# A change to a kernel

A Trainium2 kernel in raw Bass. Each change is traced through the code before it is run; then its result is given, and at the end why.

## The inputs

From the reference program:

~~~python
D_MODEL = 1024
BATCH = 1
SEQ = 512
DEPTH = 1
HEAD_DIM = 64
MIX_WIDTH = D_MODEL
ATTN_WIDTH = MIX_WIDTH // 2
ATTN_Q_HEADS = ATTN_WIDTH // HEAD_DIM
ATTN_KV_HEADS = 2
KV_WIDTH = ATTN_KV_HEADS * HEAD_DIM
WINDOW = 128
ATTN_BLOCK = 128
RWKV_WIDTH = MIX_WIDTH // 4
RWKV_HEADS = RWKV_WIDTH // HEAD_DIM
DECAY_LORA = 64
ICLR_LORA = 64
RWKV_LN_EPS = 64e-5
GLA_VAL_WIDTH = MIX_WIDTH // 4
GLA_HEADS = 4
GLA_VAL_DIM = GLA_VAL_WIDTH // GLA_HEADS
GLA_KEY_WIDTH = GLA_VAL_WIDTH // 2
GLA_KEY_DIM = GLA_KEY_WIDTH // GLA_HEADS
GLA_GATE_LORA = 16
GLA_GATE_NORMALIZER = 16.0
GLA_CHUNK = 64
IN_SPLITS = (ATTN_WIDTH, KV_WIDTH, KV_WIDTH, ATTN_WIDTH,
             3 * RWKV_WIDTH, RWKV_WIDTH,
             GLA_KEY_WIDTH, GLA_KEY_WIDTH, GLA_VAL_WIDTH, GLA_VAL_WIDTH)
IN_WIDTH = 2 * ATTN_WIDTH + 2 * KV_WIDTH + 4 * RWKV_WIDTH + 2 * GLA_KEY_WIDTH + 2 * GLA_VAL_WIDTH
NORM_EPS = 1e-6
DEPTH_2 = 2
N_META = 16
BLOCK_Q = 128
ROPE_THETA = 10000.0
RMS_EPS = 1e-6
def setup_inputs(seed=0):
    out = dict(first_inputs(seed))
    for name, value in second_inputs(seed + 1).items():
        if name != "x":
            out[name + "_2"] = value
    return out
def setup_inputs(seed=0):
    import zlib
    import numpy as np
    out = dict(_drawn_inputs(seed))
    spreads = {}
    factors = {'attn_sinks': 4.357,
     'rwkv_mu_w': 8.0,
     'rwkv_a0': 4.001,
     'rwkv_k_k': 5.165,
     'rwkv_k_a': 2.887,
     'rwkv_ln_w': 3.394,
     'rwkv_ln_b': 4.687,
     'gla_gk_b': 3.448,
     'gla_norm_w': 3.373,
     'da_lambda_q1_2': 8.0,
     'da_subln_2': 3.265,
     'dsa_norm_2': 4.327,
     'dsa_idx_k_norm_2': 5.623,
     'ffn_norm_2': 2.877,
     'ffn_conv_b_2': 2.923}
    for name, (base, spread) in spreads.items():
        noise = np.random.default_rng([zlib.crc32(name.encode()), seed]).standard_normal(out[name].shape)
        drawn = base * np.exp(spread * noise) if base else spread * noise
        out[name] = __import__('jax').numpy.asarray(drawn.astype(out[name].dtype))
    for name, factor in factors.items():
        out[name] = (out[name] * factor).astype(out[name].dtype)
    return out
~~~

## The kernel

This version passes the check below. Parts that the changes do not touch are left out, as marked.

~~~python
import math
from contextlib import ExitStack
import numpy as np
from concourse import mybir
P = 128
D = 1024
KT = D // P
T1 = 512
META = 16
T2 = T1 + META
HALF = T2 // 2
KEEP = META - 4
# ... lines 13 to 17 left out
RAW = 4
SPLIT = 2
# ... lines 20 to 36 left out
N_OUT = 8
N_DA = 24
# ... lines 39 to 45 left out
S_DA = S_OUT1 + N_OUT
# ... lines 47 to 54 left out
def build(nc, ins, out_t):
# ... lines 56 to 62 left out
    def sb(name, shape, dt=F32):
        return ctx.enter_context(nc.sbuf_tensor(name, shape, dt))
    def sem(name):
        return ctx.enter_context(nc.semaphore(name))
    class Steps:
        def __init__(self, eng, counter):
            self.eng, self.counter, self.n = eng, counter, 0
        def did(self, ins):
            ins.then_inc(self.counter, 1)
            self.n += 1
            return ins
        def settle(self):
            self.eng.wait_ge(self.counter, self.n)
        def link(self, ins):
            self.did(ins)
            self.settle()
# ... lines 79 to 82 left out
    ones = sb("ones", [P, P])
# ... lines 84 to 86 left out
    rs = sb("rs", [P, T2])
# ... lines 88 to 90 left out
    stat2 = sb("stat2", [P, 8])
# ... lines 92 to 100 left out
    hn_raw = first.enter_context(nc.sbuf_tensor("hn_raw", [P, KT * (T2 + 1)], F32))
    hn1 = hn_raw[:, 0:KT * T2].rearrange("p (k t) -> p k t", k=KT)
# ... lines 103 to 180 left out
    cr.at = max(cr.at, g_end)
# ... lines 182 to 205 left out
    rmask = first.enter_context(nc.sbuf_tensor("rmask", [P, 5 * 64], F32))
    lvlmask = first.enter_context(nc.sbuf_tensor("lvlmask", [P, 6, 64], F32))
    glamask = first.enter_context(nc.sbuf_tensor("glamask", [P, 7, T1 // 2], U8))
    diagmask = first.enter_context(nc.sbuf_tensor("diagmask", [P, P], U8))
    gblock = first.enter_context(nc.sbuf_tensor("gblock", [P, 256], F32))
    reset64 = first.enter_context(nc.sbuf_tensor("reset64", [P, T1], F32))
    reset128 = first.enter_context(nc.sbuf_tensor("reset128", [P, T1], F32))
    first.close()
    rounded = ExitStack()
    class Overlay:
        def __init__(self):
            self.at = 0
        def take(self, name, at, dims):
            if at > self.at:
                rounded.enter_context(nc.sbuf_tensor("ahead_of_" + name, [P, at - self.at], F32))
            self.at = at + int(np.prod(dims))
            return rounded.enter_context(nc.sbuf_tensor(name, [P, *dims], F32R))
# ... lines 223 to 228 left out
    rounded.close()
    ARENA2 = 29376
    raw = sb("raw", [P, RAW, KT * P])
    w_hi = sb("w_hi", [P, SPLIT, KT * P], F32R)
    w_lo = sb("w_lo", [P, SPLIT, KT * P], F32R)
    hn_hi = sb("hn_hi", [P, KT, T2], F32R)
    hn_lo = sb("hn_lo", [P, KT, T2], F32R)
    sq = sb("sq", [P, 2, T2])
    second = ExitStack()
    arena2 = second.enter_context(nc.sbuf_tensor("arena2", [P, ARENA2], F32))
    cb = Carve(arena2, ARENA2)
    cosT = cb.take(T2)
    sinT = cb.take(T2)
    kz = cb.take(8, T2)
# ... lines 243 to 248 stand in the diff
    prob_buf = cb.take(4, 2, T2)
    prob_flat = prob_buf.rearrange("p a b t -> p (a b) t")
    ki2 = prob_flat[:, 3, :]
    sel = prob_flat[:, 4:8, :]
    assert cb.at <= ARENA2 - 8 * 2 * T2 - 5 * 1024
    cb.at = ARENA2 - 8 * 2 * T2 - 5 * 1024
    vtok = cb.take(5, 1024)
    qz = cb.take(8, 2, T2)
# ... lines 257 to 273 left out
    second.close()
    heads_out = ExitStack()
    heads_out.enter_context(nc.sbuf_tensor("ahead_of_o_lo", [P, 2 * T2], F32))
    o_lo = heads_out.enter_context(nc.sbuf_tensor("o_lo", [P, KT, T2], F32R))
# ... lines 278 to 283 stand in the diff
    a_lo = third.enter_context(nc.sbuf_tensor("a_lo", [P, FT, T2], F32R))
    u_in = third.enter_context(nc.sbuf_tensor("u_in", [P, 4, T2 + 2], F32))
    u_c = third.enter_context(nc.sbuf_tensor("u_c", [P, 4, T2], F32))
    third.close()
# ... lines 288 to 296 left out
    raw_loaded = [sem(f"raw_loaded{r}") for r in range(RAW)]
    names = """once_dve once_pe once_act r_sums r_pointwise r_inputs r_norm_pe r_norm_dve r_norm_act slot_used params_in x_in consts_in meta_in out_stored dve_step act_step
        c_in c_silu x_in_2 cond_in ada_copied ada_cols lora_in gate_in gate_used norm_sq norm_sum norm_var norm_std hn_ready shift_diff lora_scaled
        lora_done in1_evac zeroed zero_cols
        s1_scores s1_soft s1_exp s1_prob s1_trans s1_pt s1_pv s1_out v1_trans v1_tok
        g_absz g_ln g_cum g_diff tables_in g_exp g_lvl g_score g_taken g_zero g_tr g_trc g_qk g_sc g_sd g_ops g_ost g_osq g_osum g_ovar g_ostd g_oinv g_orow g_done
                   r_prod r_masked r_tokps r_toksb
        r_n0 r_nready r_tps r_tsb r_xps x_upd r_wps r_wsb r_wtsb r_mps r_msb r_ups r_usb r_kps r_sps r_ssb r_dps r_dsb r_yps r_ysb
# ... lines 305 to 311 stand in the diff
    block = ctx.enter_context(nc.Block())
    def bank(b, n=T1):
        return psum[:, b, 0:n]
    def pair(g, parts=P):
# ... lines 316 to 324 left out
    def in_bank(item):
        return bank(item % 8 if item < ALONE else 4 + (item - ALONE) % 2)
# ... lines 327 to 343 left out
    def ring_hi(n):
        return ring_r[:, n % SPLIT, :]
    def ring_lo(n):
        return ring_r[:, SPLIT + n % SPLIT, :]
    MIX_ORDER = (0, 1, 2, 3, 6, 7, 4, 5)
    OUT_BANKS = (2, 6, 1, 5, 3, 7, 0, 4)
# ... lines 350 to 361 left out
    def y1(g):
        return y1_buf[:, g, :]
# ... lines 364 to 415 left out
    def hn_base(v):
        return KT * (v + 1)
    POOL_SLOTS = range(S_DSA + 3, S_DSAO + 2)
    def split_of(n):
        if n in POOL_SLOTS:
# ... lines 421 to 426 stand in the diff
        return prob1(0) if v == 2 else u_c[:, 0, :]
    def square(v, k):
        if k == 0:
            return square_sum(v)
        return prob1(1 + k % 2) if v == 2 else sq[:, k % 2, :]
    def tensor_block2(pe):
# ... lines 433 to 439 stand in the diff
        def both(g, w, x, j, k, first, last, parts=ALL):
            for a, (lo, hi) in enumerate(parts):
                o = psum[:, 2 * (g % 3) + a, 0:hi - lo]
                mm(o, w[0][:, j, :], x[0][:, k, lo:hi], start=first, stop=False)
                mm(o, w[0][:, j, :], x[1][:, k, lo:hi], start=False, stop=False)
                ins_ = mm(o, w[1][:, j, :], x[0][:, k, lo:hi], start=False, stop=last)
            return ins_
        def norm_sum(v, parts=ALL):
            pe.wait_ge(S["sq_used"], (KT - 1) * (v - 1))
            for a, (lo, hi) in enumerate(parts):
                last = mm(psum[:, 6 + a, 0:hi - lo], ones[:, :], square_sum(v)[:, lo:hi], start=True, stop=True)
            last.then_inc(S["norm_sum"], 1)
        def project(s0, groups, v, free, after=None, parts=ALL, between=None):
            for g in groups:
                w = slot(s0 + g)
                free(g)
                for k in range(KT):
                    if g == 0:
                        pe.wait_ge(S["hn_ready"], hn_base(v) + k + 1)
                    last = both(g, w, (hn_hi, hn_lo), k, k, k == 0, k == KT - 1, parts)
                    if k == KT - 1:
                        last.then_inc(S["slot_used"], 1)
                    if between:
                        between(g, k)
                if g == 0:
                    norm_sum(v, parts)
                if after:
                    after(g)
# ... lines 468 to 475 left out
        def dsa_attention():
            def scores(v):
# ... lines 478 to 480 left out
                if p is None:
                    for a in range(2):
                        for g in range(4):
                            last = mm(psum[32 * g:32 * g + 32, 2 * (v % 2) + a, 0:HALF], qlast[:, 4 * n + g, :],
# ... lines 485 to 599 left out
        def output_transposes(j):
            pe.wait_ge(S["hd_done"], j + 2)
            if j >= 2:
                pe.wait_ge(S["o_split"], j - 1)
# ... lines 604 to 608 left out
        def da_output():
# ... lines 610 to 617 left out
            for k in range(KT):
                pe.wait_ge(S["o_split"], k + 1)
                for g in range(2):
                    last = both(g, w[g], (o_hi, o_lo), k, k, k == 0, k == KT - 1)
                    if k == KT - 1:
                        last.then_inc(S["slot_used"], 1)
                if k + 2 < KT:
                    output_transposes(k + 2)
        def residual(s0, base, first_free, parts=ALL, first=0):
            for g in range(first, KT):
                w = slot(s0 + g)
# ... lines 629 to 632 left out
                for k in range(KT):
                    if g == 0:
                        pe.wait_ge(S["o_split"], base // 2 + k + 1)
                    last = both(g, w, (o_hi, o_lo), k, k, k == 0, k == KT - 1, parts)
                last.then_inc(S["slot_used"], 1)
        def residual_read(g, base):
            pe.wait_ge(S["res_done"], base + (7, 8, 6)[g])
        def ffn(i, v, s_up, s_down, base, up_parts=ALL, down_parts=ALL):
# ... lines 641 to 645 left out
            project(s_up, range(N_UP), v, free, parts=up_parts)
            n = s_down
            for g in range(KT):
# ... lines 649 to 652 left out
                for part in range(3):
                    w = slot(n)
                    for k in range(8 * part, min(8 * part + 8, FT)):
                        if g == 0:
                            pe.wait_ge(S["a_ready"], FT * i + k + 1)
                        last = both(g, w, (a_hi, a_lo), k % 8, k, k == 0, k == FT - 1, down_parts)
                    last.then_inc(S["slot_used"], 1)
                    n += 1
        pe.wait_ge(S["once_dve"], 1)
        mm(psum[:, 0, 0:2], ones[:, :], stat2[:, 0:2], start=True, stop=True).then_inc(S["once_pe"], 1)
        pe.wait_ge(S["once_act"], 1)
        def da_free(g):
            g -= 3
            if g < 0:
                return
            if g < 16:
                pe.wait_ge(S["rope_read"], g // 2 + 1)
            else:
                pe.wait_ge(S["v_ch"], g - 16 + 1)
# ... lines 672 to 678 stand in the diff
        pe.wait_ge(S["v_tok"], 8)
        pe.wait_ge(S["once_dve"], 2)
        da_attention()
        da_output()
        def da_o_free(g):
# ... lines 684 to 701 left out
        def index_key_sums():
            pe.wait_ge(S["once_act"], 2)
            pe.wait_ge(S["norm_var"], 5)
            for a in range(2):
                last = mm(psum[:, 6 + a, 0:HALF], ones[:, :], prob1(0)[:, a * HALF:(a + 1) * HALF], start=True, stop=True)
# ... lines 707 to 712 left out
        def index_scores(g, k):
# ... lines 714 to 723 left out
            for c in range(2):
                r = slice(64 * c, 64 * c + 64)
                last = mm(idx_bank(u, c), qi_sb[r, p, n * P:n * P + TILES[n][1]], ki2[r, META:keys(n)], start=True, stop=True)
# ... lines 727 to 734 left out
        project(S_DSA, range(N_DSA), 4, dsa_free, dsa_after, between=index_scores)
# ... lines 736 to 745 left out
        norm_sum(6, OUTPUT)
    def pool_block2(pool):
        g = nc.gpsimd
        def weight_rest(n):
            pool.wait_ge(S["w_hi_done"], n - S_SPLIT + 1)
            w = (n - S_DA) % SPLIT
            g.tensor_tensor(w_lo[:, w, :], raw[:, (n - S_DA) % RAW, :], w_hi[:, w, :].bitcast(F32), ALU.subtract).then_inc(S["w_split_p"], 1)
        def output_rests(base):
# ... lines 754 to 759 stand in the diff
        g.memset(qlast, 0.0).then_inc(S["zeroed"], 1)
        for n in POOL_SLOTS:
            weight_rest(n)
        output_rests(8)
    def weight_high(act, n):
        if n >= N_SLOTS:
            return
        if n < S_DA:
            act.wait_ge(S["slot_used"], n - SPLIT + 1 if n >= S_SPLIT + SPLIT else S_IN1)
# ... lines 769 to 784 stand in the diff
            weight_high(act, n + SPLIT)
        def norm_tile(v, k, gain):
            t = tokens(v)
            if v < 6:
                A(hn_hi[:, k, t], h[:, k, t], ACT.Identity, scale=gain(k)).then_inc(S["x_hi"], 1)
            if k >= 3:
                act.wait_ge(S["sq_used"], (KT - 1) * (v - 2) + k - 2)
            A(square(v, k)[:, t], h[:, k, t], ACT.Square).then_inc(S["norm_sq"], 1)
        def norm_root(v):
            act.wait_ge(S["norm_var"], v + 1)
            A(rs[:, tokens(v)], rs[:, tokens(v)], ACT.Sqrt).then_inc(S["norm_std"], 1)
        def residual(v, s0, parts, base, gain=None):
            for g in range(KT):
                for part in range(parts):
                    ahead(s0 + parts * g + part)
                act.wait_ge(S["res_done"], base + g + 1)
                norm_tile(v, g, gain)
        def scatter(i, p, dst):
            act.wait_ge(S["rope_done"], i + 1)
            for r in range(4):
                m = 4 * p + r
                for half, src in enumerate((rope_t(i, 0), rope_t(i, 3))):
                    at = 64 * (m % 2) + 32 * half
                    act.dma_start(dst(m)[at:at + 32], src[32 * r:32 * r + 32, :]).then_inc(scattered[i % 2], 16)
        def to_tokens(j):
            act.wait_ge(S["v_tr"], 8 + j + 1)
            A(vtok[:, 0:4, j * P:(j + 1) * P], psum[:, 6, :].rearrange("p (n m) -> p n m", n=4), ACT.Copy)
            A(vtok[0:16, 4, j * P:(j + 1) * P], psum[0:16, 7, 0:P], ACT.Copy).then_inc(S["v_tok"], 1)
        def output_high(j, base, func=ACT.Copy, **kw):
            act.wait_ge(S["hd_tr"], base + j + 1)
            A(o_hi[:, j, 0:4 * P], turned(j), func, **kw).then_inc(S["o_hi"], 1)
        def last_high(layer, func=ACT.Copy, **kw):
            act.wait_ge(S["o_last_tr"], layer + 1)
            A(o_hi[:, :, 4 * P:T2], turned_last(), func, **kw).then_inc(S["o_last_hi"], 1)
        def da_attention():
# ... lines 820 to 840 left out
            def square(hd):
                item = DA_ITEMS.index(hd)
                act.wait_ge(S["a_o"], item + 1)
                if item:
                    act.wait_ge(S["hd_sum"], item)
                if hd is None:
                    A(osq[:, 4, :], otok[:, 4, 0:P], ACT.Square).then_inc(S["hd_sq"], 1)
                else:
                    A(osq[:, 0:4, :], otok[:, 0:4, hd * P:(hd + 1) * P], ACT.Square).then_inc(S["hd_sq"], 1)
            def root(batch, a, b):
                act.wait_ge(S["hd_var"], batch + 1)
                A(oroot[:, a:b], oroot[:, a:b], ACT.Sqrt).then_inc(S["hd_std"], 1)
# ... lines 853 to 871 left out
        def dsa_attention():
# ... lines 873 to 879 left out
            def copy(v):
# ... lines 881 to 884 left out
                if p is None:
                    A(pt2[:, v % 2, 0, :], psum[:, 4, :], ACT.Copy)
                    A(pt2[0:16, v % 2, 1, 0:P], psum[0:16, 5, 0:P], ACT.Copy).then_inc(S["a_pt"], 1)
                else:
                    A(pt2[:, v % 2, :, 0:keys(n)], psum[:, 4:6, 0:keys(n)], ACT.Copy).then_inc(S["a_pt"], 1)
            def high(first, end):
                for p in range(first, end):
                    act.wait_ge(S["a_o"], outputs_done(max(DSA_UNITS.index((p, 3)), LAST_AT[1])))
                    A(o_hi[:, p, :], oT[:, p, :], ACT.Copy).then_inc(S["o_hi"], 1)
# ... lines 894 to 903 left out
        def ffn(i, v, s_up):
            t = tokens(v + 1)
            def product_high(m):
                act.wait_ge(S["prod_done"], FT * i + m + 1)
                A(a_hi[:, m, t], u_c[:, (2 * m + 1) % 4, t], ACT.Copy).then_inc(S["a_hi_done"], 1)
            for g in range(N_UP):
                ahead(s_up + g)
# ... lines 911 to 919 left out
        for k in range(KT):
            act.wait_ge(S["x1_done"], k + 1)
            norm_tile(2, k, lambda k: col("da_norm", k))
        def to_plain_q(m):
            return qs[:, m // 2, :]
# ... lines 925 to 932 stand in the diff
            ahead(S_DA + 2 * i + 1)
        scatter(7, 3, to_k)
        for g in range(16, N_DA):
            ahead(S_DA + g)
        da_attention()
        residual(3, S_DAO, 1, 0, lambda k: col("ffn_norm", k))
        act.dma_start(cosT, ins["cosT"]).then_inc(S["rope_in"], 16)
        act.dma_start(sinT, ins["sinT"]).then_inc(S["rope_in"], 16)
        ffn(0, 3, S_UP0)
        residual(4, S_DOWN0, 3, 8, lambda k: col("dsa_norm", k))
        ahead(S_DSA)
        A(halves(prob1(0)), pair(0), ACT.Square).then_inc(S["once_act"], 1)
        norm_root(4)
        ahead(S_DSA + 1)
        act.wait_ge(S["once_dve"], 4)
        A(k_inv, k_inv, ACT.Sqrt).then_inc(S["once_act"], 1)
        for g in range(2, N_DSA):
            ahead(S_DSA + g)
# ... lines 951 to 968 left out
    def weight_low(ve, n):
        ve.wait_ge(S["w_hi_done"], n - S_SPLIT + 1)
        nc.vector.tensor_tensor(ring_lo(n), ring_slot(n), ring_hi(n).bitcast(F32), ALU.subtract).then_inc(S["w_split_d"], 1)
    def vector_block2(ve, st):
        V = nc.vector
        def weight_low(n):
# ... lines 975 to 989 stand in the diff
                V.tensor_tensor(square_sum(v)[:, t], square_sum(v)[:, t], square(v, k)[:, t], ALU.add).then_inc(S["sq_used"], 1)
        def norm_scale(v, between=None):
            ve.wait_ge(S["norm_sum"], v + 1)
            r = rs[:, tokens(v)]
            if v < 5:
                V.tensor_scalar(halves(r), psum[:, 6:8, 0:HALF], 1.0 / D, EPS, ALU.mult, ALU.add).then_inc(S["norm_var"], 1)
            elif v == 5:
                V.tensor_scalar(halves(r), psum[:, 6:8, 0:HALF_K], 1.0 / D, EPS, ALU.mult, ALU.add).then_inc(S["norm_var"], 1)
            else:
                V.tensor_scalar(r, psum[:, 6, 0:T1], 1.0 / D, EPS, ALU.mult, ALU.add).then_inc(S["norm_var"], 1)
            if between is not None:
                weight_low(between)
            ve.wait_ge(S["norm_std"], v + 1)
            st.link(V.reciprocal(r, r))
        def scale_tables():
            st.did(V.tensor_tensor(cosT, cosT, rs[:, :], ALU.mult))
            st.link(V.tensor_tensor(sinT, sinT, rs[:, :], ALU.mult))
        def tables_times(f):
            st.did(V.tensor_scalar(cosT, cosT, f, None, ALU.mult))
            st.link(V.tensor_scalar(sinT, sinT, f, None, ALU.mult))
        rs2 = halves(rs[:, :])
        cos2, sin2 = halves(cosT), halves(sinT)
        def rope(i, s0, g, lows=True):
            if lows and g:
                weight_low(s0 + g + 2)
            ve.wait_ge(S["slot_used"], s0 + g + 2)
# ... lines 1016 to 1022 left out
            if lows and g:
                weight_low(s0 + g + 3)
            ve.wait_ge(S["rope_read"], i + 1)
            V.tensor_tensor(rope_t(i, 0), rope_t(i, 0), rope_t(i, 1), ALU.subtract)
            V.tensor_tensor(rope_t(i, 3), rope_t(i, 3), rope_t(i, 2), ALU.add).then_inc(S["rope_done"], 1)
        def values(s0, g0, base, lows):
# ... lines 1029 to 1032 left out
            for j in range(8):
                ve.wait_ge(S["slot_used"], s0 + g0 + j + 1)
# ... lines 1035 to 1044 left out
        def output_low(j, base, gain=None):
            ve.wait_ge(S["o_hi"], base + j + 1)
            low_half(o_lo[:, j, 0:4 * P], turned(j), o_hi[:, j, 0:4 * P], gain).then_inc(S["o_split"], 1)
        def last_low(layer, gain=None):
            ve.wait_ge(S["o_last_hi"], layer + 1)
            low_half(o_lo[:, :, 4 * P:T2], turned_last(), o_hi[:, :, 4 * P:T2], gain).then_inc(S["o_last"], 1)
# ... lines 1051 to 1189 left out
        def residual(v, s0, parts, base, gain=None):
            for g in range(KT):
                for part in range(parts):
                    n = s0 + parts * g + part
                    if part < parts - 1:
                        weight_low(n + 2)
                ve.wait_ge(S["slot_used"], n + 1)
# ... lines 1197 to 1203 left out
                weight_low(n + 2)
                norm_tile(v, g, gain)
        def ffn(i, v, s_up, s_down, base, gain=None):
            if i == 0:
                st.link(V.memset(u_in[:, :, 0:2], 0.0))
            norm_scale(v, s_up + 2)
            t = tokens(v + 1)
            taps = [slice(t.start + j, T2 + j) for j in range(3)]
            def product_rest(m):
                ve.wait_ge(S["a_hi_done"], FT * i + m + 1)
                V.tensor_tensor(a_lo[:, m, t], u_c[:, (2 * m + 1) % 4, t], a_hi[:, m, t].bitcast(F32), ALU.subtract).then_inc(S["a_ready"], 1)
            for g in range(N_UP):
                n = N_UP * i + g
                ve.wait_ge(S["slot_used"], s_up + g + 1)
                if i == 0:
                    V.tensor_tensor(halves(u_in[:, g % 4, 2:T2 + 2]), pair(g), rs2, ALU.mult).then_inc(S["u_evac"], 1)
                else:
                    V.tensor_tensor(halves(u_in[:, g % 4, KEEP + 2:T2 + 2]), kept_pair(g), halves(rs[:, KEEP:T2]), ALU.mult).then_inc(S["u_evac"], 1)
                if g == 0:
                    weight_low(s_up + 3)
                elif g > 1:
                    weight_low(s_up + g + 2)
# ... lines 1226 to 1232 left out
                if g % 2:
                    ve.wait_ge(S["silu_done"], (n + 1) // 2)
                    ve.wait_ge(S["conv_done"], n + 1)
                    V.tensor_tensor(c, u_c[:, (g - 1) % 4, t], c, ALU.mult).then_inc(S["prod_done"], 1)
                elif g:
# ... lines 1238 to 1246 stand in the diff
        scaled = st.n
        for g in range(KT + 2):
            if g < KT:
                st.did(V.scalar_tensor_tensor(out=y1(g), in0=y1(g), scalar=small[:, 16 + g:17 + g], in1=rs[:, 0:T1], op0=ALU.mult, op1=ALU.mult))
# ... lines 1251 to 1269 stand in the diff
        residual(3, S_DAO, 1, 0, lambda k: col("ffn_norm", k))
        ffn(0, 3, S_UP0, S_DOWN0, 8, lambda k: col("dsa_norm", k))
        norm_scale(4, S_DSA + 2)
        ve.wait_ge(S["rope_in"], 64)
        ve.wait_ge(S["slot_used"], S_DSA + 2)
        V.tensor_scalar(halves(k_own), pair(0), col("idx_norm", 0), None, ALU.mult)
        V.tensor_scalar(halves(k_other), pair(1), col("idx_norm", 1), col("half_sign"), ALU.mult, ALU.mult).then_inc(S["once_dve"], 1)
        st.link(V.tensor_tensor(k_rs, rs[:, :], rs[:, :], ALU.mult))
        ve.wait_ge(S["once_pe"], 2)
        st.link(V.scalar_tensor_tensor(out=halves(k_inv), in0=psum[:, 6:8, 0:HALF], scalar=1.0 / P, in1=halves(k_rs), op0=ALU.mult, op1=ALU.mult))
        V.tensor_scalar(k_inv, k_inv, EPS, None, ALU.add).then_inc(S["once_dve"], 1)
        scale_tables()
        ve.wait_ge(S["slot_used"], S_DSA + G_WI + 1)
# ... lines 1283 to 1286 left out
        st.did(V.tensor_tensor(k_rs, cosT, k_inv, ALU.mult))
        st.link(V.tensor_tensor(k_inv, sinT, k_inv, ALU.mult))
        st.did(V.tensor_tensor(k_own, k_own, k_rs, ALU.mult))
# ... lines 1290 to 1298 left out
        def index_sums(u):
# ... lines 1300 to 1310 left out
            if p == 3:
                d = sel[0:w, n - 1, n * P:n * P + w]
                st.did(V.tensor_tensor(d, d, causalf[0:w, 0:w], ALU.add))
# ... lines 1314 to 1346 left out
        for j in range(8):
            ve.wait_ge(S["slot_used"], S_DSA + G_V + j + 1)
# ... lines 1349 to 1356 left out
        for k in range(KT):
            V.scalar_tensor_tensor(out=h[:, k, META:T2], in0=h[:, k, META:T2], scalar=col("final_norm", k), in1=rs[:, META:T2], op0=ALU.mult, op1=ALU.mult).then_inc(S["final_done"], 1)
    @block.sync
    def _(sp):
# ... lines 1361 to 1367 left out
        def refill(n):
            if n < S_IN1 + RING1:
                sp.wait_ge(S["slot_used"], n - RING + 1)
            elif n < S_SPLIT + RING1:
                sp.wait_ge(S["slot_used"], n - RING1 + 1)
# ... lines 1373 to 1391 left out
        for n in range(S_IN1 + 10, S_DA):
# ... lines 1393 to 1399 left out
        def dsa_scatter(i):
            sp.wait_ge(S["rope_done"], i + 1)
            for r in range(4):
                m = 4 * ((i - 8) % 2 if i < 10 else (i - 10) % 4) + r
                dst = (qi_sb if i < 10 else qs if i < 14 else kz)[:, m // 2, :]
                for half, src in enumerate((rope_t(i, 0), rope_t(i, 3))):
                    at = 64 * (m % 2) + 32 * half
                    sp.dma_start(dst[at:at + 32], src[32 * r:32 * r + 32, :]).then_inc(scattered[i % 2], 16)
        sp.wait_ge(S["hn_ready"], 3 * KT)
        for r in range(RAW):
            sp.dma_start(raw[:, r, :], ins["weights"][S_DA + r]).then_inc(raw_loaded[r], 16)
        for j in range(RAW, N_SLOTS - S_DA):
            sp.wait_ge(*split_of(S_DA + j - RAW))
            sp.dma_start(raw[:, j % RAW, :], ins["weights"][S_DA + j]).then_inc(raw_loaded[j % RAW], 16)
            if S_DA + j in SCATTER_AFTER:
                dsa_scatter(SCATTER_AFTER[S_DA + j])
        for k in range(0, KT, 2):
            sp.wait_ge(S["final_done"], k + 2)
# ... lines 1418 to 1420 left out
    def _(pe):
        mm = nc.tensor.matmul
        def slot(n):
            pe.wait_ge(*ring_loaded(n))
            return ring_slot(n).rearrange("p (k m) -> p k m", k=KT)
        def split_slot(n):
            pe.wait_ge(*split_of(n))
            return [w(n).rearrange("p (k m) -> p k m", k=KT) for w in (ring_hi, ring_lo)]
        def three(out, w, k, x_hi, x_lo, start, stop):
# ... lines 1430 to 1442 stand in the diff
                last = mm(psum[:, (6, 7, 3, 2)[q], j:j + 1], ada_row[:, q, j * P:(j + 1) * P], ones[:, 0:1], start=True, stop=True)
            last.then_inc(S["ada_cols"], 1)
        pe.wait_ge(S["c_silu"], 1)
        for q in range(4):
            for m in range(4 * q, 4 * q + 4):
                pe.wait_ge(w_loaded[m % RING], 16 * (m // RING + 1))
            for k in range(KT):
                r = slice(32 * (k % 4), 32 * (k % 4) + 32)
                at = 4 * (q % 2)
                last = mm(psum[r, 2 + q, :], c_pad[:, k, :], ring[:, at:at + 4, k * P:(k + 1) * P], start=k < 4, stop=k >= 4)
            last.then_inc(S["slot_used"], 4)
# ... lines 1454 to 1463 left out
        def in1(item, g, between=None):
            w = split_slot(S_IN1 + g)
            free_bank(item)
            for k in range(KT):
                if g == 1:
                    pe.wait_ge(S["hn_ready"], KT + k + 1)
                last = three(in_bank(item), w, k, h1_hi(k), h1_lo(k), k == 0, k == KT - 1)
                if k == KT - 1:
                    last.then_inc(S["slot_used"], 1)
                if between:
                    between(k)
        w = slot(S_IN1)
        for k in range(KT):
            pe.wait_ge(S["hn_ready"], k + 1)
            last = mm(bank(0), w[:, k, :], h1[:, k, 1:T1 + 1], start=k == 0, stop=False)
        last.then_inc(S["slot_used"], 1)
        pe.wait_ge(S["shift_diff"], KT)
        pe.wait_ge(S["lora_scaled"], KT)
        for k in range(KT):
            last = mm(bank(0), loraW[:, k, :], zb_d(k), start=False, stop=k == KT - 1)
# ... lines 1484 to 1488 left out
        for j in range(5):
            free_bank(8 + j)
            mm(bank((8 + j) % 8), lora2[:, j, :], (low if j < 4 else glow), start=True, stop=True).then_inc(S["lora_done"], 1)
# ... lines 1492 to 1501 left out
        def s1_scores(u):
            n, g = units[u]
            lo = max(0, n - 1) * P
# ... lines 1505 to 1544 left out
        for g in range(12, N_IN1):
            def between(k, at=8 * (g - 12)):
# ... lines 1547 to 1606 left out
        for c, at in enumerate(G_STATE_AT):
# ... lines 1608 to 1647 left out
        for j in range(2):
            pe.wait_ge(S["g_oinv"], j + 1)
            spread_columns(bank(6 + j), g_cols[:, 8 * j:8 * j + 8]).then_inc(S["g_orow"], 1)
# ... lines 1651 to 1656 left out
        def turn(k):
# ... lines 1658 to 1661 left out
            for m in (2 * TURNS[k], 2 * TURNS[k] + 1):
                at = 64 * (m % 8)
# ... lines 1664 to 1756 left out
        for i in range(2):
            pe.wait_ge(S["r_ysb"], i + 1)
            mm(r_bank(i, 1), bones, sg[:, i, :], start=True, stop=True).then_inc(S["r_norm_pe"], 1)
# ... lines 1760 to 1764 left out
            spread_columns(r_bank(i, 0), r_cols[:, 16 + 8 * i:24 + 8 * i]).then_inc(S["r_norm_pe"], 1)
        for g in range(N_OUT):
            w = split_slot(S_OUT1 + g)
            for j, k in enumerate(MIX_ORDER):
                if g == 0:
# ... lines 1770 to 1777 stand in the diff
        g = nc.gpsimd
        g.memset(zb[:, :, 0:1], 0.0).then_inc(S["zeroed"], 1)
        def g_distance(lv):
            n = T1 // (2 << lv)
            e, b = g_e(lv), g_b.rearrange("p (n w) -> p n w", w=2 << lv)
            edge = b[:, :, (1 << lv) - 1:1 << lv].to_broadcast([P, n, 1 << lv])
            g.tensor_tensor(g_half(e, lv, 1), b[:, :, 1 << lv:2 << lv], edge, ALU.subtract)
            g.tensor_tensor(g_half(e, lv, 0), edge, b[:, :, 0:1 << lv], ALU.subtract).then_inc(S["g_diff"], 1)
# ... lines 1786 to 1789 left out
        pool.wait_ge(S["slot_used"], S_IN1 + N_IN1)
# ... lines 1791 to 1809 left out
    def _(act):
        A = nc.scalar.activation
        st = Steps(act, S["act_step"])
# ... lines 1813 to 1815 left out
        for k in range(KT):
            if k % 4 == 0:
                act.wait_ge(S["x_in_2" if k else "x_in"], 16)
            A(hn1[:, k, 0:T1], h[:, k, META:T2], ACT.Square).then_inc(S["norm_sq"], 1)
        act.wait_ge(S["norm_var"], 1)
        A(rs[:, 0:T1], rs[:, 0:T1], ACT.Sqrt).then_inc(S["norm_std"], 1)
        for q in range(4):
            act.wait_ge(S["slot_used"], 4 * q + 4)
            A(ada_row[:, q, :], psum[:, 2 + q, :], ACT.Copy).then_inc(S["ada_copied"], 1)
        for k in range(KT):
            act.wait_ge(S["hn_ready"], k + 1)
            A(h1_hi(k), h1[:, k, 1:T1 + 1], ACT.Copy).then_inc(S["x_hi"], 1)
        weight_high(act, S_SPLIT)
        weight_high(act, S_SPLIT + 1)
        def take(item):
            if item < 8 and item != 0:
                act.wait_ge(S["slot_used"], S_IN1 + item + 1)
# ... lines 1833 to 1836 left out
            else:
                act.wait_ge(S["slot_used"], S_IN1 + item - 5 + 1)
# ... lines 1839 to 1841 left out
        def ahead(g):
            act.wait_ge(S["slot_used"], S_IN1 + g + 1)
            weight_high(act, S_IN1 + g + SPLIT)
# ... lines 1845 to 1878 left out
        A(v1tok, psum[:, 7, 0:512].rearrange("p (a b) -> p a b", a=4), ACT.Copy).then_inc(S["v1_tok"], 1)
# ... lines 1880 to 1888 left out
        def s1_copy(u):
# ... lines 1890 to 1894 left out
            A(pt1[:, u % 2, 0:w], psum[:, 6, 0:w], ACT.Copy).then_inc(S["s1_pt"], 1)
# ... lines 1896 to 1924 left out
        for j in range(2):
            act.wait_ge(S["g_tr"], j + 1)
            A(g_vt[:, :, j * P:(j + 1) * P], psum[:, 4 + j, 0:512].rearrange("p (c m) -> p c m", c=4), ACT.Copy).then_inc(S["g_trc"], 1)
        act.wait_ge(S["g_tr"], 3)
        A(g_kt[:, 0:3, :], psum[:, 6, 0:384].rearrange("p (c m) -> p c m", c=3), ACT.Copy).then_inc(S["g_trc"], 1)
# ... lines 1930 to 1941 left out
        A(r_cols[:, 0:16], psum[:, 2, 0:16], ACT.Sqrt).then_inc(S["r_pointwise"], 1)
# ... lines 1943 to 1945 left out
        for j in range(2):
            act.wait_ge(S["g_ovar"], j + 1)
            A(g_cols[:, 8 * j:8 * j + 8], g_cols[:, 8 * j:8 * j + 8], ACT.Sqrt).then_inc(S["g_ostd"], 1)
        def r_tokens(k):
            act.wait_ge(S["r_tokps"], k + 1)
            m = 2 * TURNS[k]
            A(r_tok[:, m:m + 2, :, :], psum[:, 4 * (k % 2) + 3, :].rearrange("p (u q m) -> p u q m", u=2, q=4), ACT.Copy).then_inc(S["r_toksb"], 1)
        def r_copy(dst, i, b, **kw):
            return A(items(dst, i), r_bank(i, b).rearrange("p (u m) -> p u m", u=8), ACT.Copy, **kw)
# ... lines 1955 to 1969 left out
        def out_high(k):
            A(mix_hi(k), mix[:, k, :], ACT.Copy).then_inc(S["x_hi"], 1)
        for i in range(2):
            act.wait_ge(S["r_yps"], i + 1)
            A(sg[:, i, :], r_bank(i, 2), ACT.Copy).then_inc(S["r_ysb"], 1)
# ... lines 1975 to 1982 left out
        for i in range(2):
            act.wait_ge(S["r_norm_dve"], i + 3)
            A(r_cols[:, 16 + 8 * i:24 + 8 * i], r_cols[:, 16 + 8 * i:24 + 8 * i], ACT.Sqrt).then_inc(S["r_norm_act"], 1)
# ... lines 1986 to 1988 left out
        for i in range(2):
            act.wait_ge(S["r_done"], i + 1)
            out_high(4 + i)
        for g in range(N_OUT):
# ... lines 1993 to 2001 stand in the diff
        act_block2(act)
    @block.vector
    def _(ve):
        V = nc.vector
        st = Steps(ve, S["dve_step"])
        V.memset(ones[:, :], 1.0).then_inc(S["zero_cols"], 1)
        V.memset(c_pad, 0.0).then_inc(S["zero_cols"], 1)
        ve.wait_ge(S["norm_sum"], 1)
        V.tensor_scalar(rs[:, 0:T1], bank(1), 1.0 / D, 1e-6, ALU.mult, ALU.add).then_inc(S["norm_var"], 1)
        ve.wait_ge(S["norm_std"], 1)
        V.memset(h1[:, :, 0:1], 0.0)
        st.link(V.reciprocal(rs[:, 0:T1], rs[:, 0:T1]))
        for k in range(KT):
            st.did(V.tensor_tensor(h1[:, k, 1:T1 + 1], h[:, k, META:T2], rs[:, 0:T1], ALU.mult))
        st.settle()
        ve.wait_ge(S["params_in"], 16)
        for q in range(4):
# ... lines 2019 to 2022 left out
            for j in range(2):
                V.tensor_scalar(h1[:, k + j, 1:T1 + 1], h1[:, k + j, 1:T1 + 1], small[:, 8 + k + j:9 + k + j], ada[:, 4 * q + j:4 * q + j + 1],
                                ALU.mult, ALU.add).then_inc(S["hn_ready"], 1)
            if q:
                ve.wait_ge(S["hn_ready"], k)
                for j in (k - 2, k - 1):
                    V.tensor_tensor(zb_d(j), h1[:, j, 0:T1], h1[:, j, 1:T1 + 1], ALU.subtract).then_inc(S["shift_diff"], 1)
        ve.wait_ge(S["hn_ready"], KT)
        for k in range(KT - 2, KT):
            V.tensor_tensor(zb_d(k), h1[:, k, 0:T1], h1[:, k, 1:T1 + 1], ALU.subtract).then_inc(S["shift_diff"], 1)
# ... lines 2033 to 2036 left out
        weight_low(ve, S_SPLIT)
        ve.wait_ge(S["slot_used"], S_SPLIT)
        ve.wait_ge(S["shift_diff"], KT)
        for k in range(KT):
            ve.wait_ge(S["x_hi"], k + 1)
            V.tensor_tensor(h1_lo(k), h1[:, k, 1:T1 + 1], h1_hi(k).bitcast(F32), ALU.subtract).then_inc(S["hn_ready"], 1)
        weight_low(ve, S_SPLIT + 1)
        ve.wait_ge(S["zeroed"], 1)
        def token_mix(j):
            ve.wait_ge(S["in1_evac"], ALONE + 1 + j)
            st.link(V.tensor_tensor(dmix, zb[:, j, 0:T1], zb[:, j, 1:T1 + 1], ALU.subtract))
# ... lines 2048 to 2059 left out
        V.scalar_tensor_tensor(out=norm_tmp[:, 0:T1], in0=gz, scalar=-1.0, in1=gz, op0=ALU.mult, op1=ALU.min).then_inc(S["g_absz"], 1)
        weight_low(ve, S_IN1 + 8 + SPLIT)
        ve.wait_ge(S["g_ln"], 1)
        st.link(V.scalar_tensor_tensor(out=gz, in0=gz, scalar=0.0, in1=norm_tmp[:, 0:T1], op0=ALU.min, op1=ALU.subtract))
# ... lines 2064 to 2120 left out
        V.tensor_tensor(g_d[:, 1, :].rearrange("p (n w) -> p n w", w=P), b128[:, :, P - 1:P].to_broadcast([P, 4, P]), b128, ALU.subtract).then_inc(S["g_cum"], 1)
# ... lines 2122 to 2125 left out
        def g_take(lv):
            if lv == 0:
                ve.wait_ge(S["g_zero"], 1)
            for hd in range(0, 4, 2):
# ... lines 2130 to 2133 left out
                if lv < 7:
                    at = g_at[:, hd:hd + 2, :].rearrange("p h (n a w) -> p h n a w", a=2, w=1 << lv)[:, :, :, 1, :]
# ... lines 2136 to 2182 left out
        V.tensor_tensor(r_dec, r_b, r_dec, ALU.subtract).then_inc(S["r_inputs"], 1)
# ... lines 2184 to 2274 left out
        def out_low(j):
            k = MIX_ORDER[j]
            ve.wait_ge(S["x_hi"], KT + j + 1)
            V.tensor_tensor(mix_lo(k), mix[:, k, :], mix_hi(k).bitcast(F32), ALU.subtract).then_inc(S["hn_ready"], 1)
# ... lines 2279 to 2292 left out
        out_low(5)
        for i in range(2):
            ve.wait_ge(S["r_norm_pe"], i + 5)
            st.link(V.scalar_tensor_tensor(out=r_kk[:, i, :], in0=sg[:, i, :], scalar=col("ln_w", i), in1=r_bank(i, 0), op0=ALU.mult, op1=ALU.mult))
            st.link(V.scalar_tensor_tensor(out=r_kk[:, i, :], in0=r_kk[:, i, :], scalar=col("ln_b", i), in1=mix[:, 4 + i, :], op0=ALU.add, op1=ALU.add))
# ... lines 2298 to 2305 stand in the diff
        ve.wait_ge(S["gate_used"], N_GATE)
# ... lines 2307 to 2312 stand in the diff
    k, m = w.shape
    return w.reshape(k // P, P, m // P, P).transpose(2, 1, 0, 3).reshape(m // P, P, k)
def _down(w):
    g = _groups(w)
# ... lines 2317 to 2332 left out
    cut = np.cumsum([512, 128, 128, 512, 768, 256, 128, 128, 256, 256])
# ... lines 2334 to 2398 left out
def _constants():
# ... lines 2400 to 2425 left out
    return {
# ... lines 2427 to 2431 left out
        "cosT": np.tile(np.cos(ang).T, (4, 1)).astype(f32), "sinT": np.tile(np.sin(ang).T, (4, 1)).astype(f32),
    }
def kernel(**inputs):
# ... lines 2435 to 2438 left out
    ins = {k[3:]: nc.dram_tensor(k, v.shape, mybir.dt.from_np(v.dtype), kind="ExternalInput").ap() for k, v in arrays.items()}
# ... lines 2440 to 2444 left out
~~~

## The check

Each version is built for the chip and then run in the instruction-level simulator with its race detector on. The run must end, and the outputs must be finite and agree with the reference within bounds. A version can fail by a data race, a semaphore race, a deadlock, NaN or inf, wrong values, a read of memory that it has not written, or a refusal by the build. The simulator fills memory that was never written with NaN and refuses most reads of bytes that still belong to an earlier tile.

## Change 1, to the kernel above

~~~diff
--- before.py
+++ after.py
@@ -243,6 +243,7 @@
     rope_at = cb.at
     rope_buf = cb.take(2, 4, T2)
     oT = rope_buf.rearrange("p a b t -> p (a b) t")
+    vch_at = cb.at
     vch = cb.take(2, T2)
     wch = vch[:, 0, :]
     pt = cb.take(2, 4 * P)
@@ -278,6 +279,10 @@
     heads_out.enter_context(nc.sbuf_tensor("ahead_of_o_hi", [P, ARENA2 - 8 * 2 * T2 - 10 * T2], F32))
     o_hi = heads_out.enter_context(nc.sbuf_tensor("o_hi", [P, KT, T2], F32R))
     heads_out.close()
+    early = ExitStack()
+    early.enter_context(nc.sbuf_tensor("ahead_of_w_third", [P, vch_at], F32))
+    w_third = early.enter_context(nc.sbuf_tensor("w_third", [P, 2, KT * P], F32R))
+    early.close()
     third = ExitStack()
     third.enter_context(nc.sbuf_tensor("tables_again", [P, 2 * T2], F32))
     a_hi = third.enter_context(nc.sbuf_tensor("a_hi", [P, FT, T2], F32R))
@@ -305,7 +310,7 @@
                 r_done x1_done
             rope_in rope_read rope_done v_ch v_tr v_tok a_sc a_max a_exp a_prob a_tr a_pt a_pv a_o
             hd_sq hd_sum hd_var hd_std hd_tr o_last_tr o_last_hi o_last hd_done res_done u_evac conv_done silu_done a_ready
-            w_hi_done w_split_d w_split_p sq_used x_hi o_hi o_split prod_done a_hi_done final_done
+            w_hi_done w_split_d w_split_p sq_used x_hi o_hi o_split prod_done a_hi_done final_done y_sum
                     i_sc i_relu i_acc sel_done sel_spread q_last""".split()
     scattered = [sem(f"scattered{i}") for i in range(2)]
     S = {n: sem(n) for n in names}
@@ -421,6 +426,10 @@
             return S["w_split_p"], n - POOL_SLOTS.start + 1
         earlier = n - S_SPLIT + 1
         return S["w_split_d"], earlier if n < POOL_SLOTS.start else earlier - len(POOL_SLOTS)
+    def split_at(n):
+        if n == S_DA + 2:
+            return w_third[:, 0, :], w_third[:, 1, :]
+        return w_hi[:, (n - S_DA) % SPLIT, :], w_lo[:, (n - S_DA) % SPLIT, :]
     def tokens(v):
         return slice((0, KEEP, META)[max(0, v - 4)], T2)
     def square_sum(v):
@@ -433,7 +442,7 @@
         mm = nc.tensor.matmul
         def slot(n):
             pe.wait_ge(*split_of(n))
-            return [w[:, (n - S_DA) % SPLIT, :].rearrange("p (k m) -> p k m", k=KT) for w in (w_hi, w_lo)]
+            return [w.rearrange("p (k m) -> p k m", k=KT) for w in split_at(n)]
         ALL = ((0, HALF), (HALF, T2))
         KEPT = ((KEEP, KEEP + HALF_K), (KEEP + HALF_K, T2))
         OUTPUT = ((META, T2),)
@@ -672,7 +681,17 @@
         def da_after(g):
             if g > 16:
                 v_transpose(g - 17, 0)
-        project(S_DA, range(N_DA), 2, da_free, da_after)
+        first_two = [slot(S_DA), slot(S_DA + 1)]
+        for k in range(KT):
+            pe.wait_ge(S["hn_ready"], hn_base(2) + k + 1)
+            for g in range(2):
+                last = both(g, first_two[g], (hn_hi, hn_lo), k, k, k == 0, k == KT - 1)
+                if k == KT - 1:
+                    last.then_inc(S["slot_used"], 1)
+        def da_norm(g, k):
+            if g == 2 and k == 0:
+                norm_sum(2)
+        project(S_DA, range(2, N_DA), 2, da_free, da_after, between=da_norm)
         v_transpose(7, 0)
         for b in range(2):
             pe.wait_ge(scattered[b], 128 * 4)
@@ -754,6 +773,11 @@
             for k in range(KT):
                 pool.wait_ge(S["o_hi"], base + k + 1)
                 g.tensor_tensor(o_lo[:, k, :], oT[:, k, :], o_hi[:, k, :].bitcast(F32), ALU.subtract).then_inc(S["o_split"], 1)
+        for k in range(1, KT - 1):
+            pool.wait_ge(S["norm_sq"], KT * 2 + k + 1)
+            if k > 1:
+                pool.wait_ge(S["sq_used"], k - 1)
+            g.tensor_tensor(square_sum(2), square_sum(2), square(2, k), ALU.add).then_inc(S["sq_used"], 1)
         pool.wait_ge(S["norm_var"], 3)
         g.memset(da_qlast, 0.0).then_inc(S["zeroed"], 1)
         pool.wait_ge(S["norm_var"], 5)
@@ -769,16 +793,17 @@
             act.wait_ge(*ring_loaded(n))
             nc.scalar.activation(ring_hi(n), ring_slot(n), ACT.Copy).then_inc(S["w_hi_done"], 1)
             return
-        act.wait_ge(S["slot_used"], max(S_DA, n - SPLIT + 1))
+        act.wait_ge(S["slot_used"], S_DA if n == S_DA + 2 else max(S_DA, n - SPLIT + 1))
         j = n - S_DA
         act.wait_ge(raw_loaded[j % RAW], 16 * (j // RAW + 1))
-        nc.scalar.activation(w_hi[:, j % SPLIT, :], raw[:, j % RAW, :], ACT.Copy).then_inc(S["w_hi_done"], 1)
+        nc.scalar.activation(split_at(n)[0], raw[:, j % RAW, :], ACT.Copy).then_inc(S["w_hi_done"], 1)
     def act_block2(act):
         A = nc.scalar.activation
         st = Steps(act, S["act_step"])
         st.n = 1
         act.wait_ge(S["once_pe"], 1)
         A(stat2[:, 2:4], psum[:, 0, 0:2], ACT.Exp).then_inc(S["once_act"], 1)
+        A(stat2[:, 6:7], ones[:, 0:1], ACT.Sqrt)
         act.dma_start(cosT, ins["cosT"]).then_inc(S["rope_in"], 16)
         act.dma_start(sinT, ins["sinT"]).then_inc(S["rope_in"], 16)
         def ahead(n):
@@ -925,8 +950,9 @@
         def to_k(m):
             return kz[:, m // 2, :]
         for i in range(8):
-            ahead(S_DA + 2 * i)
-            if i == 0:
+            if i:
+                ahead(S_DA + 2 * i)
+            else:
                 norm_root(2)
             if i:
                 scatter(i - 1, (i - 1) % 4, to_plain_q if i <= 4 else to_k)
@@ -975,15 +1001,15 @@
             if n >= N_SLOTS:
                 return
             ve.wait_ge(S["w_hi_done"], n - S_SPLIT + 1)
-            w = (n - S_DA) % SPLIT
-            V.tensor_tensor(w_lo[:, w, :], raw[:, (n - S_DA) % RAW, :], w_hi[:, w, :].bitcast(F32), ALU.subtract).then_inc(S["w_split_d"], 1)
+            hi, lo = split_at(n)
+            V.tensor_tensor(lo, raw[:, (n - S_DA) % RAW, :], hi.bitcast(F32), ALU.subtract).then_inc(S["w_split_d"], 1)
         def norm_tile(v, k, gain):
             t = tokens(v)
             if v < 6:
                 ve.wait_ge(S["x_hi"], KT * v + k + 1)
                 V.scalar_tensor_tensor(out=hn_lo[:, k, t], in0=h[:, k, t], scalar=gain(k), in1=hn_hi[:, k, t].bitcast(F32),
                                        op0=ALU.mult, op1=ALU.subtract).then_inc(S["hn_ready"], 1)
-            if k:
+            if k and (v > 2 or k == KT - 1):
                 ve.wait_ge(S["norm_sq"], KT * v + k + 1)
                 if k > 1:
                     ve.wait_ge(S["sq_used"], (KT - 1) * (v - 2) + k - 1)
@@ -1238,9 +1264,9 @@
                     product_rest(g // 2 - 1)
             product_rest(FT - 1)
             residual(v + 1, s_down, 3, base, gain)
+        weight_low(S_DA)
         ve.wait_ge(S["norm_sum"], 2)
         V.tensor_scalar(rs[:, 0:T1], bank(1), 1.0 / D, 1e-6, ALU.mult, ALU.add).then_inc(S["norm_var"], 1)
-        weight_low(S_DA)
         weight_low(S_DA + 1)
         ve.wait_ge(S["norm_std"], 2)
         st.link(V.reciprocal(rs[:, 0:T1], rs[:, 0:T1]))
@@ -1251,19 +1277,21 @@
             if 0 < g <= KT:
                 ve.wait_ge(S["dve_step"], scaled + g)
                 V.tensor_tensor(h[:, g - 1, META:T2], h[:, g - 1, META:T2], y1(g - 1), ALU.add).then_inc(S["x1_done"], 1)
+            if g == 6:
+                weight_low(S_DA + 2)
             if g > 1:
                 norm_tile(2, g - 2, lambda k: col("da_norm", k))
         ve.wait_ge(S["once_act"], 1)
         st.link(V.tensor_tensor(stat2[:, 4:5], stat2[:, 3:4], stat2[:, 2:3], ALU.subtract))
         st.did(V.tensor_scalar(stat2[:, 4:5], stat2[:, 4:5], -LAMBDA_INIT, None, ALU.add))
         st.link(V.tensor_scalar(stat2[:, 5:6], col("subln"), 1.0 - LAMBDA_INIT, None, ALU.mult))
-        norm_scale(2, S_DA + 2)
+        norm_scale(2, S_DA + 3)
         ve.wait_ge(S["rope_in"], 32)
-        scale_tables()
-        weight_low(S_DA + 3)
+        st.did(V.scalar_tensor_tensor(out=cosT, in0=cosT, scalar=-0.125, in1=rs[:, :], op0=ALU.mult, op1=ALU.mult))
+        st.link(V.scalar_tensor_tensor(out=sinT, in0=sinT, scalar=-0.125, in1=rs[:, :], op0=ALU.mult, op1=ALU.mult))
         for i in range(8):
-            if i in (0, 4):
-                tables_times(-0.125 if i == 0 else -8.0)
+            if i == 4:
+                tables_times(-8.0)
             rope(i, S_DA, 2 * i)
         values(S_DA, 16, 0, True)
         da_attention()
@@ -1430,13 +1458,13 @@
             mm(out, w[0][:, k, :], x_hi, start=start, stop=False)
             mm(out, w[0][:, k, :], x_lo, start=False, stop=False)
             return mm(out, w[1][:, k, :], x_hi, start=False, stop=stop)
-        def norm_sums1(v):
+        def norm_sums1():
             for k in range(KT):
-                pe.wait_ge(S["norm_sq"], KT * v + k + 1)
+                pe.wait_ge(S["norm_sq"], k + 1)
                 last = mm(bank(1), ones[:, :], hn1[:, k, 0:T1], start=k == 0, stop=k == KT - 1)
             last.then_inc(S["norm_sum"], 1)
         pe.wait_ge(S["zero_cols"], 1)
-        norm_sums1(0)
+        norm_sums1()
         def ada_columns(q):
             pe.wait_ge(S["ada_copied"], q + 1)
             for j in range(4):
@@ -1770,8 +1798,8 @@
                     pe.wait_ge(S["hn_ready"], 2 * KT + j + 1)
                 last = three(bank(OUT_BANKS[g]), w, k, mix_hi(k), mix_lo(k), j == 0, j == KT - 1)
             last.then_inc(S["slot_used"], 1)
-        pe.wait_ge(S["norm_sq"], KT + 3)
-        norm_sums1(1)
+        pe.wait_ge(S["y_sum"], KT - 1)
+        mm(bank(1), ones[:, :], hn1[:, 0, 0:T1], start=True, stop=True).then_inc(S["norm_sum"], 1)
         tensor_block2(pe)
     @block.gpsimd
     def _(pool):
@@ -1993,9 +2021,11 @@
             act.wait_ge(S["slot_used"], S_OUT1 + g + 1)
             if g + SPLIT < N_OUT:
                 weight_high(act, S_OUT1 + g + SPLIT)
-            A(y1(g), bank(OUT_BANKS[g]), ACT.Copy)
+            if g < N_OUT - 1:
+                A(y1(g), bank(OUT_BANKS[g]), ACT.Copy)
             A(hn1[:, g, 0:T1], bank(OUT_BANKS[g]), ACT.Square).then_inc(S["norm_sq"], 1)
-        for n in range(S_DA, S_DA + SPLIT):
+        A(y1(N_OUT - 1), bank(OUT_BANKS[N_OUT - 1]), ACT.Copy)
+        for n in range(S_DA, S_DA + SPLIT + 1):
             weight_high(act, n)
         act.wait_ge(S["norm_var"], 2)
         A(rs[:, 0:T1], rs[:, 0:T1], ACT.Sqrt).then_inc(S["norm_std"], 1)
@@ -2298,8 +2328,16 @@
             V.tensor_tensor(mix[:, 4 + i, :], r_kk[:, i, :], rgate[:, i, :], ALU.mult).then_inc(S["r_done"], 1)
         out_low(6)
         out_low(7)
+        def add_squares(g):
+            ve.wait_ge(S["norm_sq"], KT + g + 1)
+            if g > 1:
+                ve.wait_ge(S["y_sum"], g - 1)
+            V.tensor_tensor(hn1[:, 0, 0:T1], hn1[:, 0, 0:T1], hn1[:, g, 0:T1], ALU.add).then_inc(S["y_sum"], 1)
         for g in range(N_OUT - SPLIT):
+            if g > 1:
+                add_squares(g - 1)
             weight_low(ve, S_OUT1 + g + SPLIT)
+        add_squares(N_OUT - SPLIT - 1)
         V.tensor_copy(identb[:, :], ident[:, :])
         V.tensor_scalar(causalb[:, :], causalf[:, :], -1.0, None, ALU.mult)
         V.tensor_copy(eye16b[0:16, :].rearrange("p (a m) -> p a m", a=8), ident[0:16, 0:16].rearrange("p (a m) -> p a m", a=1).to_broadcast([16, 8, 16]))
@@ -2307,6 +2345,8 @@
         st.link(V.tensor_tensor(ada[:, 16:24], ada[:, 16:24], col("ada_b", 16, 8), ALU.add))
         st.link(V.tensor_tensor(small[:, 16:24], ada[:, 16:24], col("norm_post", 0, 8), ALU.mult))
         V.tensor_tensor(stat2[:, 0:2], col("lam_q", 0, 2), col("lam_k", 0, 2), ALU.mult).then_inc(S["once_dve"], 1)
+        for g in range(N_OUT - SPLIT, N_OUT):
+            add_squares(g)
         vector_block2(ve, st)
     ctx.close()
 def _groups(w):
~~~

### Trace

1. The hunks in order.
- `vch_at` records the carve position before `vch`.
- `w_third` is a new F32R overlay [P, 2, 1024] in the arena2 range.
- `y_sum` is a new semaphore.
- `split_at(n)` sends slot S_DA+2 to `w_third`; `slot` uses it.
- PE runs DA groups 0 and 1 interleaved by k, then `project(..., range(2, N_DA), ...)` with `norm_sum(2)` inside group 2.
- Pool takes the square sums of v=2 for k=1..6.
- `weight_high` has a weaker wait for S_DA+2, and a spare Sqrt writes `stat2[:, 6:7]`.
- ACT's `ahead(S_DA)` is dropped for i=0.
- DVE `weight_low` uses `split_at`; `norm_tile` adds squares only for k=7 when v=2; weight lows move; the table scaling is fused.
- The second norm sum of block 1 becomes DVE adds into `hn1[:, 0]` and one matmul.
- ACT swaps the copy and Square for the last output group, and issues three weight highs ahead.

2. Where does `w_third` lie? cosT 528, sinT 528, kz 8·528=4224 and rope_buf 4224 give `vch_at` = 9504. The overlay covers floats 9504 to 11552. `vch` is 9504 to 10560, `pt` is 10560 to 11584, and `prob_buf` follows at 11584. So of the tiles taken from this carve `w_third` touches only `vch` and `pt`, missing rope_buf and the prob tiles that hold the squares. The carve is unchanged: prob ends at 15808, and ARENA2 − 8448 − 5120 = 15808, so the assert still holds with equality.

3. Do later owners of `vch` or `pt` collide with it? `vch` belongs to the value groups (`v_ch`, g ≥ 16), far behind `slot_used` ≥ S_DA+3. `pt` is first used in the DA attention, after all the DA projections. Both follow group 2's reads of `w_third`.

4. Do earlier owners collide? The new Copy into `w_third` waits for `slot_used` ≥ S_DA and the raw load. That covers all block 1 matmuls up to the last output group. DVE may still read `hn1` in `add_squares`, and `y1` is still live. The allocations ahead of `hn_raw` and the place of `y1_buf` are in left-out lines, so this overlap cannot be formed. No printed line shows one.

5. Are the weight high counts in order? ACT issues S_DA, +1, +2, then at i=0 `norm_root(2)` and `ahead(S_DA + 1)`, giving +3; at i=1 +4 and +5. The `w_hi_done` order is gapless. DVE lows are S_DA, +1, then +2 at g == 6, +3 in `norm_scale(2, S_DA + 3)`, then rope(1) gives +4 and +5, since `lows and g` is false at g=0. This matches `earlier = n - S_SPLIT + 1`.

6. Is a split slot overwritten early? +3 goes to w_hi[1], whose last reader is S_DA+1; it waits for `slot_used` ≥ S_DA+2, and PE posts that at k=7 of g=1. +4 goes to w_hi[0], last read by S_DA; its wait is S_DA+3, stronger than needed. Lows follow their highs through `w_hi_done`. Raw refills wait on `split_of`, which covers both reads of raw.

7. Can the start of DA lock up? PE's first two groups need lows S_DA and +1, then `hn_ready` 25..32. DVE at g == 6 needs the high of +2, which ACT issues before waiting for `norm_var` 2. Group 2 needs that low, then `norm_sum(2)` needs `sq_used` 7, all given before DVE enters `norm_scale`. DVE posts `norm_var` 3, ACT takes the root and then high +3 (`slot_used` S_DA+2, already there), and DVE's low +3 proceeds. Group 3 needs `rope_read` 1; rope(0) needs `slot_used` S_DA+2. At rope(1), low +4 needs ACT's `slot_used` S_DA+3 from group 2, and low +5 needs S_DA+4, from group 3. No cycle.

8. Are the PSUM banks free? Groups 0, 1 and 2 use banks 0/1, 2/3 and 4/5, separate while the groups interleave; the Trainium skill's PSUM page warns only against two open groups sharing a bank and quadrant. `norm_sum(2)` writes 6 and 7. All eight output banks were read by ACT before `norm_std` 2, which precedes DVE's tiles and `hn_ready` 25. `da_free` imposes nothing below g=3, so that ordering suffices.

9. Does the pool sum race? k=1 waits for `norm_sq` 18; k=2 waits for 19 and `sq_used` 1; k=6 waits for 23 and `sq_used` 5. DVE's k=7 waits for `norm_sq` 24 and `sq_used` 6, so its increment is strictly seventh. ACT reuses a square buffer at k=3 after `sq_used` 1, at k=7 after 5, which is the add of k−2. Pool's consecutive adds are chained by the semaphore, as the skill's GPSIMD page requires between dependent instructions. `tokens(2)` is 0..528, so whole tiles agree with ACT's slices. All operands are SBUF.

10. Is block 1's sum right? The loop gives adds 1..4 at g=2..5, then 5, then 6 and 7: seven increments, meeting `KT - 1`. Add g waits for `norm_sq` 8+g+1, hence squares 0..g, and for the previous `y_sum`. At loop g=5, add 4 needs output group 4, whose low was issued at loop g=2, so DVE does not starve PE. Bank 1 (output group 2) was read before its square's increment, and `y_sum` 7 follows all squares. The ones matmul over the summed tile equals the earlier eight-matmul sum.

11. Is y1(7) ordered after the swap? Its Copy now has no later `norm_sq` increment in block 1. ACT is strict FIFO, and the highs of S_DA.. and the `norm_std` Sqrt come behind it with increments. DVE waits `ve.wait_ge(S["norm_std"], 2)` before scaling y1. Closed by that line; bank 4 is rewritten only by group 2, later still.

12. Tables: `scale_tables` then −0.125 becomes one instruction per table, cosT·(−0.125)·rs, with `rope_in` 32 and rs linked before. The final table is linked. `tables_times(-8.0)` at i=4 still restores factor 1. The removed `scale_tables()` call carried no other wait.

13. The Sqrt into `stat2[:, 6:7]` reads `ones`, written at the start; columns 0..5 serve the printed uses, so no printed line touches column 6. `hn_ready` bases and `norm_sum` counts (1, 2, 3) are unchanged. `norm_sums1()` has no caller with an argument left.

14. No printed line yields a fault. The riskiest new access is the early write of `w_third` over bytes of block 1; `act.wait_ge(S["slot_used"], S_DA ...)` closes it for PE's readers, while unseen placement of `hn1` and `y1_buf` leaves a remainder, which would show as a data race. The next riskiest, the pool adds, are closed by the `sq_used` chain. The forecast is a pass.

Verdict before the run: it passes the check (chance of passing: 77 in 100).

### Result

The version passed the check. It also gave the right result on a Trainium2 chip.

## Why change 1 passed

A near version deadlocked:

~~~text
DeadlockException: Deadlock detected!
simulate(): machine quiescent with 18 timeline(s) still parked — deadlock:
  core 0 I-14386: parked on SemWait { wait: SyncWait { sync_type: semaphore, id: 140, ant_name: Some("norm_sq"), wait_mode: sem_ge_imm, wait_value: Some(18), wait_reg: None }, receive_overhead_ns: 35 }
  core 0 I-14972: parked on SemWait { wait: SyncWait { sync_type: semaphore, id: 123, ant_name: Some("slot_used"), wait_mode: sem_ge_imm, wait_value: Some(51), wait_reg: None }, receive_overhead_ns: 4 }
[cut]
~~~

From that version to this one:

~~~diff
--- before.py
+++ after.py
@@ -794,5 +794,5 @@
             nc.scalar.activation(ring_hi(n), ring_slot(n), ACT.Copy).then_inc(S["w_hi_done"], 1)
             return
-        act.wait_ge(S["slot_used"], max(S_DA, n - SPLIT + 1))
+        act.wait_ge(S["slot_used"], S_DA if n == S_DA + 2 else max(S_DA, n - SPLIT + 1))
         j = n - S_DA
         act.wait_ge(raw_loaded[j % RAW], 16 * (j // RAW + 1))
~~~

The riskiest edit makes ACT issue three highs, `for n in range(S_DA, S_DA + SPLIT + 1):`, before the `norm_var` 2 wait and the Sqrt that posts `norm_std` 2. What keeps it live is `S_DA if n == S_DA + 2 else max(S_DA, n - SPLIT + 1)`: the third high waits only for block 1's last output group and its own raw load, and neither needs anything later from ACT. `split_at` makes this possible, because `w_third` is not a ring slot still held by S_DA.

The near version waited `max(S_DA, n - SPLIT + 1)`, which is S_DA+1 for this slot, that is, for DA group 0. Group 0 needs `hn_ready` 25. DVE posts that only after `norm_std` 2, and ACT posts `norm_std` 2 only after this high: a cycle.

The wait on `slot_used` 51 is likely this one, with S_DA inferred to be 50. The wait on `norm_sq` 18 fits Pool's `KT * 2 + k + 1` at k=1, fed by ACT's `norm_tile`, which was never reached. The message does not name the engines. The rule comes from the code: an instruction on an in-order queue must not wait for work that depends on a later instruction of that queue.

The trace in hindsight. The deciding steps are 4 (`slot_used` ≥ S_DA), 6 and 7. Step 7 correctly puts the third high before the `norm_var` 2 wait and finds no cycle, but does not tie this to the weaker wait. Step 14 ranks memory overlap first and passes over this wait as a liveness risk.

Step 9 is false in "as the skill's GPSIMD page requires between dependent instructions": that page asks for the wait where a different core wrote the partitions in the preceding instruction; these adds keep the same partitions.

The recounted numbers hold: 9504, 11552, 11584 and 15808; `sq_used` 7; `y_sum` 7. Steps 4 and 14 left the placement of `hn1` and `y1_buf` open, in left-out lines; the clean race detector settles that for the simulator, and the chip run gave a right result.

To carry over. When work is moved earlier on an in-order engine queue, check that each wait it carries can be met without any later instruction of that same queue. A wait derived from a ring-slot formula needs rechecking when the buffer leaves the ring.
